# A change to a kernel

A Trainium2 kernel in Tile. Each change is traced through the code before it is run; then its result is given, and at the end why.

## The inputs

From the reference program:

~~~python
D_MODEL = 2048
BATCH = 1
SEQ = 256
DEPTH = 2
GRID_W = 64
CTX_LEN = 256
HD = 64
H_A = 8
D_A = H_A * HD
H_B = 12
HKV_B = 4
D_B = H_B * HD
KV_B = HKV_B * HD
H_C = 6
NOPE_C = 128
ROPE_DIM = 64
QK_C = NOPE_C + ROPE_DIM
V_C = 128
D_C = H_C * V_C
Q_LORA = 768
KV_LORA = 512
D_MIX = D_A + D_B + D_C
N_IN = 3 * D_A + D_B + 2 * KV_B + Q_LORA + KV_LORA + ROPE_DIM + D_MIX
NA_ROWS = 8
NA_COLS = 16
SW_WINDOW = 128
SW_BLOCK = 128
Q_BLOCK = 128
ROPE_BASE = 10000.0
ADA_SCALE = 0.5
EPS = 1e-6
NEG_INF = -1e30
DEPTH_2 = 1
MEM_LEN = 256
SG_CHUNK = 128
SG_GROUPS = 8
SG_WIDTH = D_MODEL // 2
SG_GROUP_DIM = SG_WIDTH // SG_GROUPS
GLA_HEADS = 4
GLA_DK = D_MODEL // 2
GLA_DV = D_MODEL
GLA_HEAD_K = GLA_DK // GLA_HEADS
GLA_HEAD_V = GLA_DV // GLA_HEADS
GLA_GATE_RANK = 16
GLA_TAU = 16.0
GLA_CHUNK = 64
GLA_LOG_DECAY_MIN = -1.0
XA_HEADS = 4
XA_HEAD_DIM = 128
XA_WIDTH = XA_HEADS * XA_HEAD_DIM
D_FF = 5632
CONV_WIDTH = 3
_drawn_inputs = setup_inputs
def setup_inputs(seed=0):
    out = dict(first_inputs(seed))
    for name, value in second_inputs(seed + 1).items():
        if name != "x":
            out[name + "_2"] = value
    return out
def setup_inputs(seed=0):
    import zlib
    import numpy as np
    out = dict(_drawn_inputs(seed))
    spreads = {}
    factors = {'norm_w': 8.0,
     'b_ada': 8.0,
     'qn_a': 8.0,
     'kn_a': 8.0,
     'rpb_a': 8.0,
     'qn_b': 8.0,
     'kn_b': 8.0,
     'sink_b': 8.0,
     'qa_norm': 8.0,
     'kva_norm': 8.0,
     'w_qb': 2.855,
     'qn_c': 8.0,
     'kn_c': 8.0,
     'sg_ln_b_2': 64.0,
     'ffn_conv_b_2': 31.608,
     'pre_norm_mix_2': 7.51,
     'sg_ln_g_2': 8.0,
     'sg_b_2': 8.0,
     'gla_w_gate2_2': 8.0,
     'gla_b_gate_2': 24.45,
     'gla_norm_g_2': 8.0,
     'post_norm_mix_2': 8.0,
     'pre_norm_xa_2': 8.0,
     'mem_norm_g_2': 8.0,
     'post_norm_xa_2': 8.0,
     'pre_norm_ffn_2': 8.0,
     'post_norm_ffn_2': 8.0}
    for name, (base, spread) in spreads.items():
        noise = np.random.default_rng([zlib.crc32(name.encode()), seed]).standard_normal(out[name].shape)
        drawn = base * np.exp(spread * noise) if base else spread * noise
        out[name] = __import__('jax').numpy.asarray(drawn.astype(out[name].dtype))
    for name, factor in factors.items():
        out[name] = (out[name] * factor).astype(out[name].dtype)
    return out
~~~

## The kernel

This version passes the check below. Parts that the changes do not touch are left out, as marked.

~~~python
import math
from contextlib import ExitStack
import numpy as np
import concourse.bass as bass
import concourse.tile as tile
from concourse import mybir
from concourse._compat import with_exitstack
from concourse.masks import make_identity
F32 = mybir.dt.float32
F32R = mybir.dt.float32r
AF = mybir.ActivationFunctionType
OP = mybir.AluOpType
AX = mybir.AxisListType
UNITS = 50
FIRST = 20
D = 2048
NKT = D // 128
EPS = 1e-6
NEG = -1e30
N_IN = 6208
N_IN2 = 12304
DFF = 5632
VT = {}
def _vt(name, n):
    VT[name] = (sum(v[1] for v in VT.values()), n)
for _l in range(2):
# ... lines 27 to 76 left out
_N512 = lambda n, first=0: [[(first + 512 * j, 512)] for j in range(n)]
CHUNKS = {
    "w_in0": (D, [[(1024, 512)], [(0, 256), (512, 256)], [(256, 256), (768, 256)], [(2560, 512)],
                  [(1536, 384), (2304, 128)], [(1920, 384), (2432, 128)], [(3072, 512)], [(3584, 288)],
                  [(3872, 288)]] + _Z),
    "w_in1": (D, [[(2816, 256)], [(1024, 512)], [(0, 256), (512, 256)], [(256, 256), (768, 256)], [(2304, 512)],
                  [(3584, 288)], [(3872, 288)], [(1536, 384)], [(1920, 384)], [(3072, 512)]] + _Z),
    "w_in_2": (D, [[(8192, 16), (1536, 248)], [(1784, 264)], [(1024, 512)]] + _N512(2) + _N512(12, 2048)
               + _N512(8, 8208)),
    "w_proj_a_2": (1024, _N512(4)), "w_proj_b_2": (D, _N512(4)), "w_out_2": (D, _N512(4)),
    "xa_wq_2": (D, _N512(1)), "xa_wk_2": (D, _N512(1)), "xa_wv_2": (D, _N512(1)), "xa_wo_2": (512, _N512(4)),
    "ffn_w_up_2": (D, [[(256 * b, 256), (DFF + 256 * b, 256)] for b in range(22)]),
    "ffn_w_down_2": (DFF, _N512(4)),
}
for _l in range(2):
    CHUNKS[f"w_qb{_l}"] = (768, [[(384 * j, 384)] for j in range(3)])
    CHUNKS[f"w_kvb{_l}"] = (512, _N512(3))
    CHUNKS[f"w_out{_l}"] = (D, _N512(4))
PARTS = [(0, 2), (2, 2), (4, 4), (8, 4), (12, 4)]
# ... lines 96 to 102 left out
def packed_ada(w):
    x = w[0].reshape(16, 128, 3, D)
    out = [x[:, :, :2, 128 * k0:128 * (k0 + n)].ravel() for k0, n in PARTS]
    for l, a, b in ((0, 2, 3), (1, 0, 2), (1, 2, 3)):
        out.append(w[l][:, a * D:b * D].reshape(4, 512, -1, 128).transpose(0, 2, 3, 1).ravel())
    return np.concatenate(out)
class Weights:
    def __init__(self, ap, name):
        self.ap, self.at, o = ap, {}, 0
        rows, chunks = CHUNKS[name]
        for ch in chunks:
            self.at[tuple(ch)] = o
            o += rows * sum(n for _, n in ch)
    def block(self, k0, pieces):
        n = sum(m for _, m in pieces)
        return n, bass.AP(tensor=self.ap.tensor, offset=self.ap.offset + self.at[tuple(pieces)] + k0 * 128 * n,
                          ap=[[2 * n, 128], [n, 2], [1, n]])
class Act:
    def __init__(self, T, n, make):
        self.T, self.n, self.make, self.per, self.units = T, n, make, 512 // T, []
# ... lines 123 to 126 left out
    def part(self, kt, which):
        u = kt // self.per
        self.need(u + self.ahead)
        o = kt % self.per * self.T
# ... lines 131 to 133 left out
    def tok(self, kt, col):
        return tuple(self.part(kt, w)[:, col * 128:col * 128 + 128] for w in (0, 1))
class Pair:
    def __init__(self, a, b):
        self.a, self.b = a, b
    def tok(self, kt, col):
        return self.a.tok(kt, col) if col < 2 else self.b.tok(kt, col - 2)
class K:
    every, spaced, gap = 2.0, 0.65, 1.3
    settle, hold, after, soft, lag, lag2, ahead, split_lag, unit_lag = 4.0, 6.5, 2.5, 1.2, 2.5, 3.0, 2.5, 1.2, 2.0
    nparts = 1, 1
    def __init__(self, ctx, tc, a):
        self.tc, self.nc, self.a = tc, tc.nc, a
        nc = self.nc
        self.jobs, self.running, self.next = [], [], 0.0
        self.urgent, self.asked, self.unext = [], 0, 0.0
        self.side, self.side_rate, self.side_credit = [], 0.0, 0.0
        self.now, self.late = 0.0, []
        self.const = ctx.enter_context(tc.tile_pool(name="const", bufs=1))
        self.str = ctx.enter_context(tc.tile_pool(name="stream", bufs=3))
        self.up = ctx.enter_context(tc.tile_pool(name="units", bufs=1))
        self.sm = ctx.enter_context(tc.tile_pool(name="small", bufs=8))
        self.ps = ctx.enter_context(tc.tile_pool(name="psum", bufs=1, space=bass.MemoryType.PSUM))
        self.nu = self.alt = 0
        self.vt = self.const.tile([128, NVT], F32, name="vt")
        nc.scalar.dma_start(self.vt, a["vt"])
        self.cs = self.const.tile([128, NCS], F32, name="cs")
        nc.scalar.dma_start(self.cs, a["cst"])
        self.flip = self.const.tile([128, 128], F32, name="flip")
        nc.scalar.dma_start(self.flip, a["flip"])
        self.ident = self.const.tile([128, 128], F32, name="ident")
        make_identity(nc, self.ident)
        self.ones = self.const.tile([128, 128], F32, name="ones")
        nc.vector.memset(self.ones, 1.0)
# ... lines 168 to 175 left out
    def name(self, n):
        self.nu += 1
        return f"{n}_{self.nu}"
    def U(self, name, dt=F32):
        return self.up.tile([128, 512], dt, name=self.name(name), tag="U", bufs=UNITS)
    def temp(self, name, tag="t2", bufs=3):
        return self.str.tile([128, 512], F32, name=self.name(name), tag=tag, bufs=bufs)
    def B(self, name, tag=None, bufs=2, cols=512, dt=F32):
        return self.bp.tile([128, cols], dt, name=self.name(name), tag=tag or name, bufs=bufs)
    def psum(self, tag, name="p"):
# ... lines 186 to 202 left out
    def serve(self):
# ... lines 204 to 214 left out
        while self.free() and self.now >= self.next:
            job = self.jobs.pop(0)[1]
            if isinstance(job[0], float):
                self.next = self.now + job[0]
                continue
# ... lines 220 to 233 left out
    def catch_up(self, all=True):
# ... lines 235 to 264 left out
    def copy(self, out, in_, scale=None):
        nc = self.nc
        self.alt = (self.alt + 1) % 6
        if self.alt:
            if scale is None:
# ... lines 270 to 274 left out
        elif scale is None:
# ... lines 276 to 281 left out
    def halves(self, src, new=None):
        hi, lo = (new or self.U)("hi", dt=F32R), (new or self.U)("lo", dt=F32R)
# ... lines 284 to 288 left out
    def weights(self, w, k0, pieces):
        nc = self.nc
        raw = self.str.tile([128, 2, 512], F32, name=self.name("raw"), tag="raw", bufs=3)
        n, src = w.block(k0, pieces)
        nc.sync.dma_start(raw[:, :, :n], src)
        out = []
        for j in range(2):
            hi = self.str.tile([128, 512], F32R, name=self.name("hi"), tag="hi", bufs=4)
            lo = self.str.tile([128, 512], F32R, name=self.name("lo"), tag="lo", bufs=4)
            self.split(hi[:, :n], lo[:, :n], raw[:, j, :n])
            out.append((hi, lo))
        return out
    def dense(self, act, kts, w, pieces, cols, evac, what="d", skip={}):
# ... lines 302 to 304 left out
        for i in range(0, len(kts), 2):
            ks = kts[i:i + 2]
            wt = self.weights(w, ks[0], pieces)
            steps = [(kt, t) for kt in ks for t in cols]
            if ks[-1] == kts[-1]:
                steps.sort(key=lambda s: cols.index(s[1]))
            for kt, t in steps:
                hi, lo = wt[kt - ks[0]]
                first, last = kt == kts[0], kt == kts[-1]
                xh, xl = act.tok(kt, t)
                a = slice(skip.get(t, 0), n)
                nc.tensor.matmul(ps[t][:, a], lhsT=xh, rhs=hi[:, a], start=first, stop=False)
# ... lines 317 to 321 left out
    def denseT(self, act, w, pieces, evac, what="e"):
        nc = self.nc
        T, per, nk = act.T, act.per, act.n
        nt = sum(p[1] for p in pieces) // 128
        banks = [self.psum("d", what) for _ in range(-(-nt // per))]
        for k0 in range(0, nk, 2):
            for j, (hi, lo) in enumerate(self.weights(w, k0, pieces)):
                kt = k0 + j
                xh, xl = act.part(kt, 0), act.part(kt, 1)
                for c in range(nt):
                    s = slice(c * 128, c * 128 + 128)
                    p = banks[c // per][:, c % per * T:c % per * T + T]
                    nc.tensor.matmul(p, lhsT=hi[:, s], rhs=xh, start=kt == 0 and c % per == 0, stop=False,
                                     skip_group_check=True)
                    nc.tensor.matmul(p, lhsT=hi[:, s], rhs=xl, start=False, stop=False, skip_group_check=True)
                    nc.tensor.matmul(p, lhsT=lo[:, s], rhs=xh, start=False, stop=kt == nk - 1, skip_group_check=True)
                self.tick(3 * nt * T / 2400)
        evac(banks)
    def sumsq(self, tiles):
        nc = self.nc
        ss, out = self.small(len(tiles)), self.small(1)
        for i, t in enumerate(tiles):
            scr = self.temp("scr")
# ... lines 345 to 349 left out
    def unit(self, T, ks, src, gain=None, rb=None, shift=None, new=None):
        nc = self.nc
        n = len(ks) * T
        pt = self.psum("s", "tr")
        for j, kt in enumerate(ks):
            for t in range(T // 128):
                o = j * T + t * 128
                nc.tensor.transpose(pt[:, o:o + 128], src(kt, t), self.ident)
        if gain is None:
            return self.halves(pt[:, :n], new)
        h = self.temp("h")
        for j, kt in enumerate(ks):
            for s in range(T // 256):
                a = slice(j * T + s * 256, j * T + s * 256 + 256)
                if rb is None:
                    nc.vector.tensor_scalar(h[:, a], pt[:, a], gain(kt, s), None, op0=OP.mult)
                else:
                    nc.vector.scalar_tensor_tensor(h[:, a], pt[:, a], gain(kt, s), rb[:, s * 256:s * 256 + 256],
                                                   op0=OP.mult, op1=OP.mult)
                if shift is not None:
                    nc.scalar.activation(h[:, a], h[:, a], AF.Identity, bias=shift(kt, s))
        hi, lo = self.U("hi", dt=F32R), self.U("lo", dt=F32R)
# ... lines 372 to 381 left out
    def rows(self, r, out):
        pt = self.psum("t", "rb")
        for t, x in enumerate(r):
# ... lines 385 to 387 left out
    def normT(self, X, gain, shift=None, ss=None, rb=None):
        T = 128 * len(X)
        per = 512 // T
        rb = [rb] if rb is not None else []
        def make(u):
            if not rb:
                r = [self.rstd(ss[t] if ss else self.sumsq(X[t]), 1, D) for t in range(len(X))]
                rb.append(self.rows(r, self.temp("rb", tag="rb", bufs=2)))
            return self.unit(T, [u * per + i for i in range(per)],
                             lambda kt, t: X[t][kt // 4][:, kt % 4 * 128:kt % 4 * 128 + 128], gain, rb[0], shift)
        return Act(T, NKT, make)
    def scores(self, qk, nk, mask=None, sink=None):
        nc = self.nc
        self.catch_up()
        S = self.psum("s", "S")
        for i, (a, b) in enumerate(qk):
            nc.tensor.matmul(S[:, :nk], lhsT=a, rhs=b, start=i == 0, stop=i == len(qk) - 1,
                             skip_group_check=True)
        if mask is not None:
            o, m = mask
            w = m.shape[-1]
            nc.vector.tensor_add(S[:, o:o + w], S[:, o:o + w], m)
        nm = self.small(4)
        nc.vector.tensor_reduce(nm[:, 0:1], S[:, :nk], op=OP.max, axis=AX.X, negate=True)
        if sink is not None:
            nc.vector.tensor_tensor(nm[:, 0:1], nm[:, 0:1], sink[1], op=OP.min)
        P = self.temp("P", tag="P", bufs=3)
        nc.scalar.activation(P[:, :nk], S[:, :nk], AF.Exp, bias=nm[:, 0:1], accum_out=nm[:, 1:2])
        if sink is not None:
            nc.scalar.activation(nm[:, 2:3], sink[0], AF.Exp, bias=nm[:, 0:1])
        return P, nm, nk, sink is not None
    def divide(self, P, nm, nk, more):
# ... lines 420 to 423 left out
        nc.vector.tensor_scalar(P[:, :nk], P[:, :nk], nm[:, 3:4], None, op0=OP.mult)
        return P
    def turn(self, P, nk, PT, q):
        pt = self.psum("t", "pT")
        for i in range(nk // 128):
            self.nc.tensor.transpose(pt[:, 128 * i:128 * i + 128], P[:, 128 * i:128 * i + 128], self.ident)
        for i in range(0, nk // 128, 2):
            self.copy(PT[i // 2].rearrange("p (k q) -> p k q", k=2)[:, :, q * 128:q * 128 + 128],
                      pt[:, 128 * i:128 * i + 256].rearrange("p (k q) -> p k q", k=2))
    def PT(self, nk):
        return [self.temp("PT", tag="PT", bufs=5) for _ in range(nk // 256)]
    def values(self, parts, nk):
        nc = self.nc
        po = self.psum("o", "o")
        n = nk // 128
        for i in range(n):
            for p0, PT, vs in parts:
                nc.tensor.matmul(po[p0:p0 + vs[i].shape[-1], :256], lhsT=vs[i],
                                 rhs=PT[i // 2][:, i % 2 * 256:i % 2 * 256 + 256], start=i == 0, stop=i == n - 1,
                                 skip_group_check=True)
        return po[:, :256]
class Block1(K):
    def silu_c(self):
# ... lines 447 to 451 left out
        row = self.temp("c")[:32, :128]
        nc.scalar.dma_start(row, self.a["c"])
        nc.scalar.activation(row, row, AF.Silu)
        self.silu = self.dram.tile([2, D], F32, name="silu")
# ... lines 456 to 460 left out
    def finish_ada(self, l, k0, n):
        nc = self.nc
        t = self.adaT[l]
        sh, sc = t[:, 0, :, k0:k0 + n], t[:, 1, :, k0:k0 + n]
        vs, vc, vn = (self.v(f"{x}{l}", k0, n)[:, None].to_broadcast([128, 2, n]) for x in ("shift", "scale", "norm"))
        nc.vector.scalar_tensor_tensor(sc, sc, 1.0, vc, op0=OP.add, op1=OP.add)
        nc.vector.tensor_mul(sc, sc, vn)
        nc.vector.tensor_add(sh, sh, vs)
    def ada_pe(self, k0, n, cst, done):
        nc = self.nc
        w = self.a["w_ada"]
        W = 128 * n
        st = {}
        def step(kt):
            if kt == 0:
                st[0] = self.psum("o", "ada")
            acc = st[0]
            at = w.offset + k0 * 128 * D * 2 + kt * 128 * 2 * W
            if 2 * W <= 512:
                raw = self.temp("raw", tag="PT", bufs=5)
                nc.sync.dma_start(raw[:, :2 * W], bass.AP(tensor=w.tensor, offset=at, ap=[[2 * W, 128], [1, 2 * W]]))
                raws = raw[:, :W], raw[:, W:2 * W]
            else:
                raws = [self.temp("raw", tag="PT", bufs=5) for _ in range(2)]
                for b in range(2):
                    nc.sync.dma_start(raws[b], bass.AP(tensor=w.tensor, offset=at + b * W, ap=[[2 * W, 128], [1, W]]))
            for b in range(2):
                q = 64 * (kt % 2) + 32 * b
                nc.tensor.matmul(acc[q:q + 32, :W], lhsT=cst[:, kt, :], rhs=raws[b], start=kt < 2,
                                 stop=kt >= NKT - 2, skip_group_check=True)
        def end():
            sb = self.temp("ada")
            nc.scalar.activation(sb[:, :W], st[0][:, :W], AF.Copy)
            pt = self.psum("t", "ada")
            for j in range(n):
                nc.tensor.transpose(pt[:, 128 * j:128 * j + 128], sb[:, 128 * j:128 * j + 128], self.ident)
            pv = pt[:, :W].rearrange("p (j h b r) -> p b r j h", j=n, h=2, b=2)
            out = self.ada_tile(0)[:, :, :, k0:k0 + n]
            for b in (1, 0):
                nc.vector.tensor_reduce(out[:, b], pv[:, b, 0:2], op=OP.add, axis=AX.X)
            self.finish_ada(0, k0, n)
            done()
        return [lambda kt=kt: step(kt) for kt in range(NKT)] + [end]
    def ada_steps(self, l, b0, nb, streams):
        nc = self.nc
        w, ns, n = self.a["w_ada"], len(streams), 16 * nb
        st = {}
        at0 = w.offset + ((0 if l == 0 else 16) + (0 if l == 0 else 16 * b0)) * D * 128 + 2 * D * D
        def step(q, i):
            if q == i == 0:
                st["p"] = self.B("adaP", bufs=1, cols=256)[:, :ns * n * 4].rearrange("p (s k q) -> p s k q", s=ns, q=4)
            if i == 0:
                for s in streams:
                    st[s] = self.B("cb")
                    nc.sync.dma_start(st[s], bass.AP(tensor=self.silu.tensor, offset=self.silu.offset + s * D + q * 512,
                                                     ap=[[0, 128], [1, 512]]))
            for k in (2 * i, 2 * i + 1):
                raw = self.B("raw2", bufs=3)
                nc.sync.dma_start(raw, bass.AP(tensor=w.tensor, offset=at0 + (q * n + k) * 128 * 512,
                                               ap=[[512, 128], [1, 512]]))
                for s in streams:
                    nc.vector.scalar_tensor_tensor(self.temp("scr"), raw, 1.0, st[s], op0=OP.mult, op1=OP.mult,
                                                   accum_out=st["p"][:, s, k, q:q + 1])
            if q == 3 and i == n // 2 - 1:
                end()
        def end():
# ... lines 527 to 531 left out
            else:
# ... lines 533 to 536 left out
                row = self.temp("gate")[:16 * ns, :128]
                nc.scalar.activation(row, pt[:16 * ns, :128], AF.Copy)
                self.gates[l] = self.dram.tile([ns, D], F32, name=f"gates{l}")
                nc.sync.dma_start(self.gates[l].rearrange("s (k p) -> (s k) p", p=128), row)
        return [lambda q=q, i=i: step(q, i) for q in range(4) for i in range(n // 2)]
    def gate(self, l, s, n):
        g, row = self.N("G"), self.gates[l]
        self.nc.sync.dma_start(g, bass.AP(tensor=row.tensor, offset=row.offset + s * D + n * 512,
                                          ap=[[0, 128], [1, 512]]))
        return g
    def rope_tables(self, l):
# ... lines 548 to 551 left out
        nc.gpsimd.dma_start(g, bass.AP(tensor=vb.tensor, offset=vb.offset + l * 268, ap=[[0, 128], [1, 268]]))
        for i, n in enumerate(("qb", "kb", "qc", "kc")):
# ... lines 554 to 567 left out
    def rope(self, out, x, which, t):
        nc = self.nc
        C, S = self.rt[which]
        H = x.shape[1]
        tmp = self.temp("rt")[:, :H * 64]
        hs = x.ap[1][0]
        sw = bass.AP(tensor=x.tensor, offset=x.offset + 16, ap=[list(x.ap[0]), [hs, H], [32, 2], [-16, 2], [1, 16]])
# ... lines 575 to 579 left out
    def head_rstd(self, x, dim, extra=None):
        nc = self.nc
        H, d = x.shape[1], x.shape[2]
        sv = self.temp("sq")[:, :H * d].rearrange("p (n d) -> p n d", n=H)
# ... lines 584 to 586 left out
        if extra is not None:
# ... lines 588 to 591 left out
    def stacked(self, src, cols, scales, outs, pars, low=None, back=False):
        nc = self.nc
        pt = self.psum("s", "st")
        for i, t in enumerate(cols):
            o = pt[:, i * 128:i * 128 + 128]
            if back and t < 2:
                nc.tensor.matmul(o, lhsT=src(t), rhs=self.flip, start=True, stop=True, skip_group_check=True)
            else:
                nc.tensor.transpose(o, src(t), self.ident)
        n = 128 * len(cols)
        parts = [(slice(0, n), scales[0])] if len(scales) == 1 else [(slice(0, 256), scales[0]),
                                                                     (slice(256, n), scales[1])]
        half = lambda x: slice(64 * x, 64 * x + 64)
        low_parts = []
        for i, (out, par) in enumerate(zip(outs, pars)):
            dst = out[half(1 - par)] if low is None else low[half(i)]
            for a, sc in parts:
                x = pt[half(i), a]
                for h in [par] if low is None else [0, 1]:
                    if sc is None or isinstance(sc, float):
                        nc.scalar.activation(out[half(h), a], x, AF.Copy, scale=1.0 if sc is None else sc)
                    else:
                        nc.scalar.activation(out[half(h), a], x, AF.Identity, scale=sc[half(i)])
                low_parts.append((dst[:, a], x, sc if sc is None or isinstance(sc, float) else sc[half(par)],
                                  out[half(par), a].bitcast(F32)))
        def rest():
            for dst, x, sc, hi in low_parts:
                if sc is None:
                    nc.vector.tensor_sub(dst, x, hi)
                else:
                    nc.vector.scalar_tensor_tensor(dst, x, sc, hi, op0=OP.mult, op1=OP.subtract)
        self.defer(self.split_lag, rest)
    def split_scaled(self, hi, lo, x, sc):
        nc = self.nc
        if sc is None:
            return self.split(hi, lo, x)
        nc.scalar.activation(hi, x, AF.Identity, scale=sc)
        nc.vector.scalar_tensor_tensor(lo, x, sc, hi.bitcast(F32), op0=OP.mult, op1=OP.subtract)
    def toT(self, rows, cols, scales, put, parts=1):
        nc = self.nc
        W = 512 if max(cols) > 1 else 256
        per = 512 // W
        def go(i0):
            us = [self.U("T", dt=F32R if parts == 2 else F32) for _ in range(parts)]
            pt = self.psum("s", "toT")
            for i in range(i0, min(i0 + per, len(rows))):
                b = (i - i0) * W
                for t in cols:
                    nc.tensor.transpose(pt[:, b + t * 128:b + t * 128 + 128], rows[i](t), self.ident)
                a = slice(b, b + W)
                if parts == 2:
                    self.split_scaled(us[0][:, a], us[1][:, a], pt[:, a], scales[i])
                else:
                    self.copy(us[0][:, a], pt[:, a], scales[i])
                put(i, *[u[:, a] for u in us])
        return [lambda i0=i0: go(i0) for i0 in range(0, len(rows), per)]
    def layer(self, l, h, hl, hcols, qcols, x_get, x_put):
        nc, a = self.nc, self.a
        both = hcols == qcols
        w_in = self.w(f"w_in{l}")
        KTS = list(range(NKT))
        T = 128 * len(qcols)
        per = 512 // T
        streams = [0, 1] if both else [0]
        N, V, Q, KK, KL, Yu, Zu = {}, {}, {}, {}, {}, {}, {}
        ready = set()
        def Y(ct):
            if ct // per not in Yu:
                Yu[ct // per] = self.U("Y")
            return Yu[ct // per][:, ct % per * T:ct % per * T + T]
        def to_nat(key):
            def f(t, ps, o=0):
                x = N[key, t] = self.N(key)
                self.copy(x[:, o:o + ps.shape[-1]], ps)
            return f
        def to_va(t, ps):
            V["va", t] = self.U("va")
            self.copy(V["va", t], ps)
        def vb_part(t, ps):
            if ("vb", t // 2) not in V:
                V["vb", t // 2] = self.U("vb")
# ... lines 673 to 703 left out
        def pair(key, i):
            return lambda t: N[key, t][:, i * 64:i * 64 + 128]
        def q_stack(g, key, m, i, cols, scales):
            def go():
                for hd in (2 * m, 2 * m + 1):
                    if T == 512 or hd % 2 == 0:
                        u = self.U("q", dt=F32R)
                    Q[g, hd] = u[:, 512 - T:] if hd % 2 else u[:, :T]
                self.stacked(pair(key, i), cols, scales, [Q[g, 2 * m], Q[g, 2 * m + 1]],
                             [(h // 3 if g == "b" else h) % 2 for h in (2 * m, 2 * m + 1)], back=g == "a")
            return go
        def k_stack(g, key, m, i, scales):
            def go():
                KL[g, m] = self.U("kl", dt=F32R)
                for k in range(2):
                    KK[g, 2 * m + k] = self.U("k", dt=F32R)
                self.stacked(pair(key, i), hcols, scales, [KK[g, 2 * m], KK[g, 2 * m + 1]], [0, 1], KL[g, m])
            return go
        def norm_b(key, t, nq, nk):
            x = N[key, t]
            xv = x[:, :(nq + nk) * 64].rearrange("p (n d) -> p n d", n=nq + nk)
            yield from normed(x, nq + nk)
            if t < 2:
                o = N[key, t] = self.N("ro")
                ov = o.rearrange("p (n d) -> p n d", n=8)
                if nq:
                    self.rope(ov[:, :nq], xv[:, :nq], "qb", t)
                if nk:
                    self.rope(ov[:, nq:nq + nk], xv[:, nq:], "kb", t)
# ... lines 733 to 737 left out
        def attend(job, makes, ms):
            for i, m in enumerate(ms):
# ... lines 740 to 743 left out
        def lora_norm(seg, cols, gname):
# ... lines 745 to 756 left out
            lora[seg] = Act(Tl, n // 128, lambda u: self.unit(
                Tl, [u * pl + i for i in range(pl)], lambda kt, t: src[cols[t]][kt],
                lambda kt, s: self.v(f"{gname}{l}", kt)))
        def proc_kpe():
            def go(t):
                x = N.pop(("kpe", t))
                kss[t] = self.B("kss", bufs=4, cols=1)
                nc.scalar.activation(self.temp("sq")[:, :64], x, AF.Square, accum_out=kss[t])
# ... lines 765 to 770 left out
            self.urge(go, hcols)
        def keys(s):
            return (0, 512, (0, 1, 2, 3)) if s == 0 else (256, 256, (2, 3))
        def job_ab(g, m, s):
            k0, nk, kts = keys(s)
            PTs, P, Hs = {}, {}, {}
            def load(hd, q):
# ... lines 778 to 780 left out
                for r in range(2):
                    base = ((l * 8 + hd) * 15 + 7 - (2 * q + r)) * 128
                    nc.sync.dma_start(Hv[64 * r:64 * r + 64], bass.AP(tensor=rp.tensor, offset=rp.offset + base,
                                                                      ap=[[1, 64], [128, 4], [1, 64]]))
                nc.gpsimd.tensor_tensor(Hv, Hv, self.c("amask")[:, None, :].to_broadcast([128, 4, 64]), op=OP.add)
            def first(hd, q):
                t = 2 * s + q
                kw = {}
                if (hd, q) in Hs:
                    kw["mask"] = (0, Hs[hd, q])
                if g == "b":
                    kw["sink"] = (self.sink[:, hd:hd + 1], self.nsink[:, hd:hd + 1])
                    if s == 0:
                        kw["mask"] = (128, self.c("bm0")) if t == 0 else (0, self.c("bm1"))
                kv = hd // 3 if g == "b" else hd
                r = slice(kv % 2 * 64, kv % 2 * 64 + 64)
                x, ks = Q[g, hd][:, t * 128:t * 128 + 128], slice(k0, k0 + nk)
                P[hd, q] = self.scores([(x, KK[g, kv][:, ks]), (x[r], KL[g, kv // 2][r, ks])], nk, **kw)
            def part(hd, q):
                P[hd, q] = self.divide(*P[hd, q])
            def second(hd, q):
                if q == 0:
                    PTs[hd] = self.PT(nk)
                self.turn(P.pop((hd, q)), nk, PTs[hd], q)
            def val(hd, kt):
                if g == "a":
                    return V["va", kt][:, hd * 64:hd * 64 + 64]
                o = kt % 2 * 256 + hd // 3 * 64
                return V["vb", kt // 2][:, o:o + 64]
            def end():
                po = self.values([(64 * i, PTs[2 * m + i], [val(2 * m + i, kt) for kt in kts]) for i in range(2)], nk)
                y = Y(m if g == "a" else 4 + m)[:, 256 * s:256 * s + 256]
                if Hs:
                    back = bass.AP(tensor=po.tensor, offset=po.offset + 63, ap=[list(po.ap[0]), [64, 4], [-1, 64]])
                    nc.vector.tensor_copy(y.rearrange("p (a b) -> p a b", a=4), back)
                else:
                    self.copy(y, po)
                ready.add((m if g == "a" else 4 + m, s))
            for hd in (2 * m, 2 * m + 1):
                for q in range(2):
                    st = [lambda hd=hd, q=q: load(hd, q), self.ahead] if g == "a" and s == 0 else []
                    st += [lambda hd=hd, q=q: first(hd, q), self.soft, lambda hd=hd, q=q: part(hd, q), self.lag, lambda hd=hd, q=q: second(hd, q)]
                    self.push(*st, *([self.lag2, end] if hd % 2 and q else []))
        def job_c(hd, s):
            k0, nk, kts = keys(s)
            j, po = hd // 2, hd % 2 * 64
            st, P = {}, {}
            def first(q):
                tt = slice((2 * s + q) * 128, (2 * s + q) * 128 + 128)
                ks = slice(k0, k0 + nk)
                r = slice(po, po + 64)
                x, y, z = ([p[:, tt] for p in Q["c", hd]], [p[:, ks] for p in KK["c", hd]], Q["cr", hd][:, tt])
                P[q] = self.scores([(x[0], y[0]), *([(x[0], y[1]), (x[1], y[0])] if len(x) == 2 else []),
                                    (z, KK["cr", hd][:, ks]), (z[r], KL["cr", j][r, ks])], nk)
            def part(q):
                P[q] = self.divide(*P[q])
            def second(q):
                if q == 0:
                    st[0] = self.PT(nk)
                self.turn(P.pop(q), nk, st[0], q)
            def end():
                vs = [V[kt // 2, j][:, kt % 2 * 256 + hd % 2 * 128:kt % 2 * 256 + hd % 2 * 128 + 128] for kt in kts]
                p = self.values([(0, st[0], vs)], nk)
                ct = 10 + hd
                o = ct % per * T + 256 * s
                nc.vector.tensor_mul(Y(ct)[:, 256 * s:256 * s + 256], p, Zu[ct // per][:, o:o + 256])
                ready.add((ct, s))
            self.push(lambda: first(0), self.soft, lambda: part(0), self.lag, lambda: second(0))
            self.push(lambda: first(1), self.soft, lambda: part(1), self.lag, lambda: second(1), self.lag2, end)
        def z_chunk(ct0):
            def evac(banks):
                for i, p in enumerate(banks):
                    u = ct0 // per + i
                    if u * per >= 10:
                        Zu[u] = self.U("Z")
                        nc.scalar.activation(Zu[u], p, AF.Silu)
                        continue
                    assert all((u * per + k, s) in ready for k in range(per) for s in streams)
                    x = self.temp("sz")
# ... lines 860 to 863 left out
        def dn(pieces, cols, evac, what, skip={}):
            self.side_rate = self.rates[what]
            self.dense(h if cols == hcols else hl, KTS, w_in, pieces, cols, evac, what=f"L{l}{what}", skip=skip)
# ... lines 867 to 873 left out
        def group_a():
# ... lines 875 to 881 left out
            self.urge(lambda t: norm(0, t), hcols, makes[0])
            self.urge(lambda t: norm(1, t), hcols)
            attend(ja, makes, range(4))
        if both:
# ... lines 886 to 890 left out
            dn([(2560, 512)], hcols, multi((256, vb_part), (256, cq_part(0))), "vb")
            for i in range(2):
                dn([(1536 + 384 * i, 384), (2304 + 128 * i, 128)], hcols, to_nat(f"b{i}"), "b")
                makes = [[q_stack("b", f"b{i}", 3 * i + k, 2 * k, hcols, q_sc)] for k in range(3)]
                self.urge(lambda t, i=i: norm_b(f"b{i}", t, 6, 2), hcols,
# ... lines 896 to 899 left out
            dn([(3072, 512)], hcols, cq_part(256), "cq")
            lora_norm("cq", qcols, "qa_norm")
            dn([(3584, 288)], hcols, ckv_part(0), "ckv")
            dn([(3872, 288)], hcols, ckv_part(288), "ckv")
            lora_norm("ckv", hcols, "kva_norm")
# ... lines 905 to 908 left out
        else:
            dn([(2816, 256)], qcols, cq_part(0), "cq")
            dn([(1024, 512)], hcols, to_va, "va")
            for i in range(2):
                dn(A(i), hcols, to_nat(f"a{i}"), "a", {2: 256, 3: 256})
            group_a()
            dn([(2304, 512)], hcols, multi((256, to_nat("kb")), (256, vb_part)), "kb")
            self.urge(lambda t: norm_b("kb", t, 0, 4), hcols)
            dn([(3584, 288)], hcols, ckv_part(0), "ckv")
            dn([(3872, 288)], hcols, ckv_part(288), "ckv")
            lora_norm("ckv", hcols, "kva_norm")
# ... lines 920 to 932 left out
        def c_put(kind, j):
            def put(i, *x):
                (Q if kind == "q" else KK)["c", 2 * j + i] = x
            return put
        def r_stack(kind, j, src, cols, scales):
            def go():
                if kind == "q":
                    u = [self.U("q", dt=F32R) for _ in range(T // 256)]
                    outs, low = [u[0][:, :T], u[-1][:, 512 - T:]], None
                    Q["cr", 2 * j], Q["cr", 2 * j + 1] = outs
                else:
                    outs, low = [self.U("k", dt=F32R) for _ in range(2)], self.U("kl", dt=F32R)
                    KK["cr", 2 * j], KK["cr", 2 * j + 1] = outs
                    KL["cr", j] = low
                self.stacked(lambda t: src[t][:, 384:512] if kind == "q" else src[t][:, 256:384], cols, scales, outs,
                             [0, 1], low)
            return go
        np_ = self.nparts[l]
        def c_q(j):
            self.dense(lora["cq"], list(range(6)), wq, [(384 * j, 384)], qcols, to_nat("qc"), what=f"L{l}qc")
            src = {}
            xs = {t: N.pop(("qc", t)) for t in qcols}
            def norm(t):
                x = src[t] = xs[t]
# ... lines 957 to 960 left out
                y = self.temp("rq")[:, :128].rearrange("p (n d) -> p n d", n=2) if t < 2 else o
# ... lines 962 to 969 left out
        def c_k(j):
            def evac(t, ps):
# ... lines 972 to 974 left out
                if (t // 2, j) not in V:
                    V[t // 2, j] = self.U("vc")
                self.copy(V[t // 2, j][:, t % 2 * 256:t % 2 * 256 + 256].rearrange("p (n d) -> p n d", n=2),
                          pv[:, :, 128:256])
            self.dense(lora["ckv"], list(range(4)), wk, [(512 * j, 512)], hcols, evac, what=f"L{l}kc")
            src = {}
            xs = {t: N.pop(("kc", t)) for t in hcols}
# ... lines 982 to 990 left out
            self.urge(norm, hcols,
                      self.toT(pairs(src, 2), hcols, [g, g], c_put("k", j), np_) + [r_stack("k", j, src, hcols, [None])])
# ... lines 993 to 1004 left out
        act = Act(T, NKT, gated)
# ... lines 1006 to 1009 left out
        for j in range(4):
            def evac(t, ps):
# ... lines 1012 to 1014 left out
                tmp = self.temp("ot")
# ... lines 1016 to 1021 left out
                nc.scalar.activation(self.temp("sq"), xo[t, j], AF.Square, accum_out=ss[t][:, j:j + 1])
# ... lines 1023 to 1034 left out
    def first_products(self, h, w, chunks):
        h.limit = sum(PARTS[0])
        def steps(i):
            k0, n = PARTS[i]
            def done():
                h.limit = k0 + n
                h.need(k0 + 1)
            return self.ada_pe(k0, n, self.cst, done)
        h.need(1)
        self.side_rate = self.rates["first"]
        for i, (k0, n) in enumerate(PARTS):
# ... lines 1046 to 1048 left out
            self.every = n * len(chunks) * 2.56 / FIRST
            for pieces, put, dst in chunks:
                evac = put if i == 0 else lambda t, ps: self.nc.vector.tensor_add(dst(t), dst(t), ps)
                self.dense(h, list(range(k0, k0 + n)), w, pieces, [0, 1, 2, 3], evac, what="L0first")
            self.flush()
        self.every = K.every
    def block1(self):
        nc, a, tc = self.nc, self.a, self.tc
        with ExitStack() as es:
            self.bp = es.enter_context(tc.tile_pool(name="blk1", bufs=1))
            self.dram = es.enter_context(tc.tile_pool(name="dram", bufs=1, space=bass.MemoryType.DRAM))
            X, loads = [], []
            for nm in ("x", "ctx"):
                for t in range(2):
                    X.append([self.U("x0") for _ in range(4)])
# ... lines 1064 to 1067 left out
            for l in range(2):
                for i, (n, k, sc) in enumerate((("qn_a", "qa", 0.125), ("qn_b", "qb", 0.125),
# ... lines 1070 to 1075 left out
            self.cst = self.B("cstat", tag="cb").rearrange("p (k m) -> p k m", m=32)
            nc.vector.memset(self.cst, 0.0)
            nc.vector.tensor_copy(self.cst[:, :, 0:2], self.cv.rearrange("p s k -> p k s"))
            def mod(l, o):
                t = self.ada_tile(l)
                return (lambda kt, s: t[:, 1, s + o, kt:kt + 1]), (lambda kt, s: t[:, 0, s + o, kt:kt + 1])
            first = self.ada_pe(*PARTS[0], self.cst, lambda: None)
            pt = self.psum("s", "rb")
            for i, (x, src) in enumerate(loads):
                nc.sync.dma_start(x, src)
                first[i]()
                if i % 4 == 3:
                    r = self.rstd(self.sumsq(X[i // 4]), 1, D)
                    if i == len(loads) - 1:
                        first[-1]()
                    self.row(pt, i // 4, r)
            rb = self.temp("rb", tag="rb", bufs=2)
            nc.vector.tensor_copy(rb, pt)
            h = self.normT(X, *mod(0, 0), rb=rb)
            self.spill = self.dram.tile([256, D], F32, name="x1d")
            def xget(l):
# ... lines 1097 to 1104 left out
            self.rates = dict(first=0, vb=0.2, b=0.2, z=0.2, cq=0.2, ckv=0.2, c=0, out=0.2)
            X, ss = self.layer(0, h, h, [0, 1, 2, 3], [0, 1, 2, 3], xget(0), lambda t, j: self.U("x1"))
# ... lines 1107 to 1114 left out
            X, ss = self.layer(1, Pair(hl, hc), hl, [0, 1, 2, 3], [0, 1], xget(1),
                               lambda t, j: self.U("x2"))
        return X, ss
class Block2(Block1):
    def bcast(self, off, n, new):
        vb = self.a["vb"]
        out = []
        for j in range(0, n, 512):
            t = new("row")
            self.nc.gpsimd.dma_start(t, bass.AP(tensor=vb.tensor, offset=vb.offset + off + j, ap=[[0, 128], [1, 512]]))
            out.append(t)
        return out
    def gain(self, name):
        return lambda kt, s: self.v(name, kt)
    def post(self, X, off, out=None):
        nc = self.nc
        g = self.bcast(off, D, self.U)
        y = {}
        ss = [self.small(4) for _ in range(2)]
        def evac(j):
            def f(t, ps):
                nc.scalar.activation(self.temp("sq"), ps, AF.Square, accum_out=ss[t][:, j:j + 1])
                y[t, j] = self.U("y")
                nc.vector.tensor_mul(y[t, j], ps, g[j])
            return f
        def close():
            s2 = [self.small(4) for _ in range(2)]
            tot = []
            rs = []
            for t in range(2):
                s1 = self.small(1)
                nc.vector.tensor_reduce(s1, ss[t], op=OP.add, axis=AX.X)
                rs.append(self.rstd(s1, 1, D))
            for j in range(4):
                for t in range(2):
# ... lines 1150 to 1154 left out
                    if out is not None:
                        nc.sync.dma_start(out[0, t * 128:t * 128 + 128, j * 512:j * 512 + 512], X[t][j])
            for j in range(4) if out is None else []:
                for t in range(2):
                    nc.scalar.activation(self.temp("sq"), X[t][j], AF.Square, accum_out=s2[t][:, j:j + 1])
            if out is None:
# ... lines 1161 to 1165 left out
    def mixer(self, X, ss):
# ... lines 1167 to 1169 left out
        KTS = list(range(NKT))
# ... lines 1171 to 1186 left out
        def vs_part(j, o):
            def f(t, ps):
                if (t, j) not in vs:
                    vs[t, j] = self.U("vs")
# ... lines 1191 to 1201 left out
        def decay(t, j):
# ... lines 1203 to 1205 left out
            l, e = self.B("la", tag="m", bufs=4), self.U("e")
# ... lines 1207 to 1225 left out
        def exps(ch):
            u, o = ch // 2, ch % 2 * 256
            if o == 0:
                ec[u], en[u], eb[u] = self.U("ec"), self.U("en"), self.U("eb")
# ... lines 1230 to 1235 left out
            for dst, k, sc in ((ec, 0, 1.0), (en, 0, -1.0), (eb, 1, 1.0)):
                nc.scalar.activation(dst[u][:, o:o + 256].rearrange("p (t q) -> p t q", t=2), pv[:, k], AF.Exp, scale=sc)
# ... lines 1238 to 1242 left out
        lg = self.bcast(3 * D, 1024, lambda n: self.B(n, tag="ln", bufs=4))
        lb = self.bcast(3 * D + 1024, 1024, lambda n: self.B(n, tag="ln", bufs=4))
# ... lines 1245 to 1273 left out
        V = {}
        def e_v(j):
            def f(t, ps):
                V[t, j] = self.U("v")
# ... lines 1278 to 1282 left out
        for c in range(2):
            def e_q(banks):
                for b, p in enumerate(banks):
                    u = 2 * c + b
                    nc.vector.scalar_tensor_tensor(ec[u], p, 1.0 / 16.0, ec[u], op0=OP.mult, op1=OP.mult)
            def e_k(banks):
                for b, p in enumerate(banks):
# ... lines 1290 to 1295 left out
        def gla(hd):
            qa, ka, kb = ec[hd], en[hd], eb[hd]
            at = self.B("gat")
            st = {}
            def inner():
# ... lines 1301 to 1311 left out
                for t in T2:
                    o = t * 256
                    nc.vector.tensor_mul(at[:, o:o + 128], p[:, t * 128:t * 128 + 128], self.c("tri"))
                    nc.vector.tensor_copy(at[0:64, o + 64:o + 128], p[0:64, 256 + t * 64:320 + t * 64])
# ... lines 1316 to 1320 left out
            def cross():
# ... lines 1322 to 1326 left out
                self.copy(at[:, 128:256], p[:, 0:128])
            def values(half):
                po = self.psum("o", "glv")
                for i in range(2):
                    c = slice((2 * half + i) * 128, (2 * half + i) * 128 + 128)
                    nc.tensor.matmul(po[:, i * 256:i * 256 + 256], lhsT=V[0, hd][:, c], rhs=at[:, 0:256], start=True,
                                     stop=False, skip_group_check=True)
                    nc.tensor.matmul(po[:, i * 256 + 128:i * 256 + 256], lhsT=V[1, hd][:, c], rhs=at[:, 256:384],
                                     start=False, stop=True, skip_group_check=True)
                O[hd, half] = self.U("o")
                nc.vector.tensor_copy(O[hd, half], po)
                st["sq", half] = self.B("osq", bufs=4)
                nc.scalar.activation(st["sq", half], O[hd, half], AF.Square)
# ... lines 1340 to 1354 left out
        for hd in range(4):
            gla(hd)
        ya, yb = [], []
        for c in range(2):
            def e_u(banks):
                for b, p in enumerate(banks):
                    x = self.temp("gu")
# ... lines 1362 to 1366 left out
        for c in range(4):
            def e_og(banks):
                for b, p in enumerate(banks):
                    x = self.temp("og")
# ... lines 1371 to 1379 left out
        for n in range(4):
            sg = {}
            def e_m(i):
                def f(banks):
                    for b, p in enumerate(banks):
# ... lines 1385 to 1387 left out
            def e_p(i):
                def f(banks):
                    for b, p in enumerate(banks):
# ... lines 1391 to 1411 left out
    def memory(self):
        X = []
        for t in range(2):
            X.append([self.U("mem") for _ in range(4)])
# ... lines 1416 to 1418 left out
    def cross(self, X, ss, M):
        nc, a = self.nc, self.a
        T2 = [0, 1]
        KTS = list(range(NKT))
        Kt, Q, V, o = [], [], {}, {}
        def e_k(banks):
            for p in banks:
                Kt.append(self.U("xk"))
                self.copy(Kt[-1], p)
        def e_q(banks):
            for p in banks:
                Q.append(self.U("xq"))
# ... lines 1431 to 1437 left out
        PT = {}
        def job(hd, q):
            P = {}
            b = hd % 2 * 256
            def first():
# ... lines 1443 to 1450 left out
        for hd in range(4):
# ... lines 1452 to 1455 left out
        units = []
# ... lines 1457 to 1471 left out
        units = []
# ... lines 1473 to 1544 left out
def kernel(**inputs):
# ... lines 1546 to 1554 left out
    outs = [nc.dram_tensor(f"out_{i}_dram", s, _mybir.dt.from_np(np.dtype(d)), kind="ExternalOutput").ap()
# ... lines 1556 to 1560 left out
~~~

## The check

Each version is built for the chip and then run in the instruction-level simulator with its race detector on. The run must end, and the outputs must be finite and agree with the reference within bounds. A version can fail by a data race, a semaphore race, a deadlock, NaN or inf, wrong values, a read of memory that it has not written, or a refusal by the build. The simulator fills memory that was never written with NaN and refuses most reads of bytes that still belong to an earlier tile. Tile gives a tile its slot at its first write; tiles of one tag take their slots in the order in which the code first writes them, while other ready work may be reordered; a deadlock over slots is found when the kernel is built. The race detector takes semaphore waits and drains, with what follows from them, as order. Queue order serves between TensorE's matmuls and transposes, except in the row-tile case below; on another engine it does not order a compute instruction's write after an earlier compute instruction's read, whatever the distance. It also counts as data races, when nothing orders them, two engines on one PSUM bank and 32-partition quadrant, reads included; two matmuls from different row tiles of one tiling mode into one bank and quadrant; and two Pool instructions in which different Q7 cores both read or both write the same 16 partitions, the cores being counted from each operand's start partition. A wait on an engine's compute instruction covers its earlier compute instructions. Most reads of SBUF or PSUM bytes last written under another tensor's name are refused, padding included.

## Change 1, to the kernel above

~~~diff
--- before.py
+++ after.py
@@ -141,7 +141,7 @@
 class K:
     every, spaced, gap = 2.0, 0.65, 1.3
     settle, hold, after, soft, lag, lag2, ahead, split_lag, unit_lag = 4.0, 6.5, 2.5, 1.2, 2.5, 3.0, 2.5, 1.2, 2.0
-    nparts = 1, 1
+    nparts = 2, 2
     def __init__(self, ctx, tc, a):
         self.tc, self.nc, self.a = tc, tc.nc, a
         nc = self.nc
@@ -604,7 +604,7 @@
         half = lambda x: slice(64 * x, 64 * x + 64)
         low_parts = []
         for i, (out, par) in enumerate(zip(outs, pars)):
-            dst = out[half(1 - par)] if low is None else low[half(i)]
+            dst = out[half(1 - par)] if low is None else low[i][half(i)]
             for a, sc in parts:
                 x = pt[half(i), a]
                 for h in [par] if low is None else [0, 1]:
@@ -620,6 +620,8 @@
                     nc.vector.tensor_sub(dst, x, hi)
                 else:
                     nc.vector.scalar_tensor_tensor(dst, x, sc, hi, op0=OP.mult, op1=OP.subtract)
+            for i, t in enumerate(low or []):
+                nc.vector.tensor_copy(t[half(1 - i), :n], t[half(i), :n].bitcast(F32))
         self.defer(self.split_lag, rest)
     def split_scaled(self, hi, lo, x, sc):
         nc = self.nc
@@ -714,10 +716,10 @@
             return go
         def k_stack(g, key, m, i, scales):
             def go():
-                KL[g, m] = self.U("kl", dt=F32R)
-                for k in range(2):
-                    KK[g, 2 * m + k] = self.U("k", dt=F32R)
-                self.stacked(pair(key, i), hcols, scales, [KK[g, 2 * m], KK[g, 2 * m + 1]], [0, 1], KL[g, m])
+                hs = [(g, 2 * m), (g, 2 * m + 1)]
+                for k in hs:
+                    KK[k], KL[k] = self.U("k", dt=F32R), self.U("kl", dt=F32R)
+                self.stacked(pair(key, i), hcols, scales, [KK[k] for k in hs], [0, 1], [KL[k] for k in hs])
             return go
         def norm_b(key, t, nq, nk):
             x = N[key, t]
@@ -793,9 +795,8 @@
                     if s == 0:
                         kw["mask"] = (128, self.c("bm0")) if t == 0 else (0, self.c("bm1"))
                 kv = hd // 3 if g == "b" else hd
-                r = slice(kv % 2 * 64, kv % 2 * 64 + 64)
                 x, ks = Q[g, hd][:, t * 128:t * 128 + 128], slice(k0, k0 + nk)
-                P[hd, q] = self.scores([(x, KK[g, kv][:, ks]), (x[r], KL[g, kv // 2][r, ks])], nk, **kw)
+                P[hd, q] = self.scores([(x, KK[g, kv][:, ks]), (x, KL[g, kv][:, ks])], nk, **kw)
             def part(hd, q):
                 P[hd, q] = self.divide(*P[hd, q])
             def second(hd, q):
@@ -823,15 +824,14 @@
                     self.push(*st, *([self.lag2, end] if hd % 2 and q else []))
         def job_c(hd, s):
             k0, nk, kts = keys(s)
-            j, po = hd // 2, hd % 2 * 64
+            j = hd // 2
             st, P = {}, {}
             def first(q):
                 tt = slice((2 * s + q) * 128, (2 * s + q) * 128 + 128)
                 ks = slice(k0, k0 + nk)
-                r = slice(po, po + 64)
                 x, y, z = ([p[:, tt] for p in Q["c", hd]], [p[:, ks] for p in KK["c", hd]], Q["cr", hd][:, tt])
                 P[q] = self.scores([(x[0], y[0]), *([(x[0], y[1]), (x[1], y[0])] if len(x) == 2 else []),
-                                    (z, KK["cr", hd][:, ks]), (z[r], KL["cr", j][r, ks])], nk)
+                                    (z, KK["cr", hd][:, ks]), (z, KL["cr", hd][:, ks])], nk)
             def part(q):
                 P[q] = self.divide(*P[q])
             def second(q):
@@ -941,9 +941,9 @@
                     outs, low = [u[0][:, :T], u[-1][:, 512 - T:]], None
                     Q["cr", 2 * j], Q["cr", 2 * j + 1] = outs
                 else:
-                    outs, low = [self.U("k", dt=F32R) for _ in range(2)], self.U("kl", dt=F32R)
+                    outs, low = ([self.U(x, dt=F32R) for _ in range(2)] for x in ("k", "kl"))
                     KK["cr", 2 * j], KK["cr", 2 * j + 1] = outs
-                    KL["cr", j] = low
+                    KL["cr", 2 * j], KL["cr", 2 * j + 1] = low
                 self.stacked(lambda t: src[t][:, 384:512] if kind == "q" else src[t][:, 256:384], cols, scales, outs,
                              [0, 1], low)
             return go
~~~

### Trace

**Step 1. Hunks in order.**
- `nparts = 2, 2`: `toT` in `c_q` and `c_k` gets `np_` = 2 in both layers (`c_k` prints it; the `c_q` call is left out). It writes two F32R tiles of tag "U" per group instead of one F32 tile.
- `stacked`: `low` becomes a list of two tiles, indexed `low[i][half(i)]`.
- `rest`: two VectorE copies fill each low tile's other 64 partitions.
- `k_stack`: two "kl" tiles per pair instead of one, keyed by head.
- `job_ab`: the second product uses all 128 rows of `x` and `KL[g, kv]`.
- `job_c`: the same for `KL["cr", hd]`; `po` and `r` go.
- `r_stack`: two "kl" tiles, keys 2j and 2j+1.
- Unchanged: `UNITS = 50`, the slot count of tag "U".

**Step 2. Is the new copy in the right place, and legal?** `for i, t in enumerate(low or [])` stands at the indentation of `for dst, x, sc, hi in low_parts`, so it runs once, after the subtractions. For i=0 it reads rows 0-63 and writes 64-127; for i=1 the reverse. The sources are exactly the `low[i][half(i)]` rows that the subtractions wrote. `hcols` has four entries, so n=512 and the whole width is written. Operands are SBUF fp32-sized with one input; starts are 0 and 64. For queries `low` is None and the loop is empty. VectorE reads what VectorE just wrote, which needs a semaphore, and Tile supplies it through its access history. Nothing fails here.

**Step 3. Are the values right?** `Q[g, hd]` holds q_hi in half par and q_lo in the other; KK holds k_hi in both. The first product gives (q_hi+q_lo)·k_hi. Previously `x[r]` with `KL[r]` gave q_hi·k_lo. Now KL holds k_lo in both halves, so the second gives (q_hi+q_lo)·k_lo. That adds the tiny lo·lo term and completes the product. For group b, kv = hd // 3 runs 0..3 and keys (g,0)..(g,3) exist, since m is 0 and 1. For "cr" the keys 2j and 2j+1 cover hd 0..5. Contraction is 128 rows on both operands.

**Step 4. Does the two-part path match up?** `put(i, *[u[:, a] for u in us])` stores a list of two; `job_c` then takes `len(x) == 2` and multiplies hi·hi, hi·lo, lo·hi, with dtype F32R on both sides. `split_scaled` takes `scales[i]`, either None or a column, and writes both tiles. The generator unpacking in `r_stack` yields two lists of two. No name is unbound in the printed lines.

**Step 5. Is there room in tag "U" in group b, layer 0?** T = 512, so per = 1 in `h`: 16 units × 2 (hi, lo) = 32 slots, needed until the z products. Add Y of group a (4), vb (2), KK (4), KL (4, was 2). With the last pair's Q (2) and Y up to 5 of b: 32+4+2+4+4+2+5 = 53. That count needs correction: KK and KL of heads 0 and 1 end after query head 5, so by m=4 only KK 2 and KL 2 remain. The sum is 32+4+2+2+2+2+5 = 49, and 50 at the sixth Y. Lookahead of the next Q can pass 50, but lines 740-743 are left out. This point is tight and does not decide.

**Step 6. Does the c phase in layer 0 fit?** By then z is finished and `h` may be gone, which favours the change. What must be live before the first `job_c` score can free anything:
- Y of ct 0..9: per = 1, so 10 slots. They are kept for `act = Act(T, NKT, gated)`, created after the c work.
- Zu for ct 10..15: `Zu[u] = self.U("Z")`, 6 slots. Each is read in `end` of its own head.
- `lora["cq"]`: 768/128 = 6 k-tiles, T = 512, hi and lo from `self.U`: 12 slots. All are reread by each j (`list(range(6))`).
- `lora["ckv"]`: 4 k-tiles × 2 = 8 slots, reread for each j.
- V: `V[t // 2, 0]`: 2 slots.
- Q, j=0: `toT` has W = 512, per = 1, so two calls with 2 tiles each = 4, plus "cr" 2 = 6 (was 4).
- K, j=0: `toT` 4, KK "cr" 2, KL "cr" 2 = 8 (was 2+2+1 = 5).

Sum now: 10+6+12+8+2+6+8 = 52. Before: 10+6+12+8+2+4+5 = 47. The limit is 50.

**Step 7. Can any of the 52 be freed first?** A score of head 0 reads `Q["c",0]`, `KK["c",0]`, `Q["cr",0]`, `KK["cr",0]` and `KL["cr",0]`. The makes list is `self.toT(...) + [r_stack(...)]`, so both heads' c tiles are first written before the cr tiles, and tiles of one tag are first written in that order. The score therefore cannot run until the last of these has a slot. Y waits for the output projection, Zu for the scores, and V for the values product. The lora tiles wait for j=1 and j=2, whose denses come later in code and whose Q, K and V tiles come behind in the tag's order.

**Step 8. Does the order in the left-out lines 993-1004 rescue it?** If all `c_q` run first, cq's 12 go but Q is 18: 10+6+8+2+18+8 = 52. If all `c_k` run first, ckv's 8 go but K is 24 and V 6: 10+6+12+24+6+6 = 64. Moving z later would keep `h`'s 32 too. Each order exceeds 50, while the old sizes stay at 47 for the alternating order.

**Step 9. Is it a refusal for space instead?** The pool's byte size is set by bufs=UNITS × 2 KiB and does not grow. No extra bytes are asked for; the slots simply never come free.

**Step 10. Weighing.** Arithmetic, names and the new copies hold. The fault is slot demand: at least 52 simultaneously live tiles of tag "U" against 50, with the first release behind the last allocation. The scheduler should find this while building, so it precedes any value or race. The remaining doubt is the left-out handling of z, Y and lora. The forecast is a deadlock over slots.

Verdict before the run: it deadlocks (chance of passing: 8 in 100).

### Result

The version deadlocked.

~~~text
DeadlockException: Deadlock detected!
Tile H_3401_13141 (needed by I-13142, InstDMACopy from kernel.py::785) is waiting for a slot of tag 'H' of pool 'blk1' (bufs=4); all of that tag's slots are held by H_3357_12953, H_3358_12966, H_3362_12989, H_3371_13022.
Tile rCqc_2976_11308 (needed by I-11310, InstTensorTensor from kernel.py::556) is waiting for a slot of tag 'rCqc' of pool 'blk1' (bufs=1); all of that tag's slots are held by rCqc_460_1875.
Tile rSqc_2977_11309 (needed by I-11311, InstTensorTensor from kernel.py::563) is waiting for a slot of tag 'rSqc' of pool 'blk1' (bufs=1); all of that tag's slots are held by rSqc_461_1876.
Tile cb_2601_9929 (needed by I-9930, InstDMACopy from kernel.py::515) is waiting for a slot of tag 'cb' of pool 'blk1' (bufs=2); all of that tag's slots are held by cb_1910_7390, cb_1911_7392.
Tile raw2_2448_9357 (needed by I-9358, InstDMACopy from kernel.py::519) is waiting for a slot of tag 'raw2' of pool 'blk1' (bufs=3); all of that tag's slots are held by raw2_2402_9204, raw2_2405_9210, raw2_2445_9351.
Tile kl_2218_8526 (needed by I-8550, InstTensorTensor from kernel.py::620) is waiting for a slot of tag 'U' of pool 'units' (bufs=50); all of that tag's slots are held by T_2162_8318, T_2163_8319, T_2165_8327, T_2166_8328, T_2205_8490, T_2206_8491, T_2208_8499, T_2209_8500, Y_1084_4141, Y_1159_4453, Y_1233_4761, Y_1414_5444, Y_1533_5896, Y_1625_6293, Y_642_2506, Y_751_2896, Y_848_3269, Y_960_3662, Z_1831_7080, Z_1832_7082, Z_1833_7084, Z_1834_7086, Z_2027_7852, Z_2028_7854, hi_2040_7878, hi_2044_7889, hi_2048_7915, hi_2057_7949, hi_2061_7973, hi_2070_8007, hi_2087_8066, hi_2091_8077, hi_2111_8 [cut]
Tile Ss_2228_8584 (needed by I-8585, InstMatmult from kernel.py::404) is waiting for a slot of tag 's' of pool 'psum' (bufs=2); all of that tag's slots are held by Ss_2225_8574, sts_2220_8528.
[cut]
~~~

## Trying a fix

Steps 6 and 7 found this: kl_2218, needed at line 620, waits for tag 'U' with bufs=50, where 52 are demanded. The printed holders, whose list is cut, fit: eight T, ten Y, six Z. Four stream buffers, 8 KiB, can become four more slots.

~~~diff
--- before.py
+++ after.py
@@ -12,5 +12,5 @@
 OP = mybir.AluOpType
 AX = mybir.AxisListType
-UNITS = 50
+UNITS = 54
 FIRST = 20
 D = 2048
@@ -289,11 +289,11 @@
     def weights(self, w, k0, pieces):
         nc = self.nc
-        raw = self.str.tile([128, 2, 512], F32, name=self.name("raw"), tag="raw", bufs=3)
+        raw = self.str.tile([128, 2, 512], F32, name=self.name("raw"), tag="raw", bufs=2)
         n, src = w.block(k0, pieces)
         nc.sync.dma_start(raw[:, :, :n], src)
         out = []
         for j in range(2):
-            hi = self.str.tile([128, 512], F32R, name=self.name("hi"), tag="hi", bufs=4)
-            lo = self.str.tile([128, 512], F32R, name=self.name("lo"), tag="lo", bufs=4)
+            hi = self.str.tile([128, 512], F32R, name=self.name("hi"), tag="hi", bufs=3)
+            lo = self.str.tile([128, 512], F32R, name=self.name("lo"), tag="lo", bufs=3)
             self.split(hi[:, :n], lo[:, :n], raw[:, j, :n])
             out.append((hi, lo))
~~~

The 52 live tiles fit in 54 slots, with one of the two spare for the first Y of head 0. One raw buffer gives back 4 KiB, one hi and one lo 2 KiB each, so the byte total stays level. A pair of weight rows needs one raw, two hi and two lo, so the smaller counts suffice. The remaining risks are lookahead of the next pair, layer 1's larger sets, and a left-out user of these tags. Chance of passing: 72 in 100.

The patched version passed the check.

The pass confirms that four more "U" slots let the build order the kernel and that the values hold. It was not run on a chip. The patch cures the fault and keeps the change whole; it gives up one `raw`, one `hi` and one `lo` buffer, so less room for loading and splitting weights ahead. These are three stream buffers, not the four that the try names; their 8 KiB per partition are right. That no left-out line also uses these stream tags was a guess. Neither the slot count nor each smaller buffer count was tested alone. A single `kl` in `r_stack` would save only one slot.

## Why change 1 failed

The deciding rule is in the message and the check's text: a tile waits for a free slot of its tag, and a cycle of such waits stops the build. Before the change, `nparts = 1, 1` and the single rope `kl` of `r_stack` held the same phase to 47 tiles, within the 50 slots. The waits on "s" and likely those on 'H', 'cb' and 'raw2' follow from the one on "U".

On a chip. The build stops while the instructions are being ordered, so no program exists and nothing reaches a chip.

The trace in hindsight. The forecast was right, and steps 6 and 7 decided it. In step 4, `put(i, *x)` stores a tuple of two, not a list, which changes nothing. Step 6 counts one tile too many for the first score: head 0 reads `KL["cr", 0]` but not head 1's `kl`, which `rest` writes after it. Up to that score the sum is 51, so 52 in steps 6 and 10 is not a strict minimum, and the first order of step 8 is also over by the same tile. Both 51 and 52 exceed 50, so the forecast stands. Steps 5, 7 and 8 leaned on left-out lines for lookahead, for the reader of `Y` and for the order of the c work. The failing run settles that all ten `Y` and six `Z` are live there and that step 5's tight group b did not stop the build first. That the earlier group of four `T` is Q's is inferred from the name numbers. The patched version shows that 54 slots are enough for every phase, layer 1 included; it does not show the exact peak. The other orders in step 8 were not run.

To carry over. When a change makes more tiles of a tag with a fixed slot count, or keeps them live longer, add up every tile of that tag live at the fullest phase, up to the first instruction whose completion frees one, and compare the sum with the slot count.
